# A change to a kernel

A Trainium2 kernel in raw Bass. Each change is traced through the code before it is run; then its result is given, and at the end why.

## The inputs

From the reference program:

~~~python
D_MODEL = 2048
BATCH = 1
SEQ = 256
DEPTH = 1
EPS = 1e-6
ROPE_THETA = 10000.0
Q_BLOCK = 128
MLA_HEADS = 8
MLA_Q_RANK = 768
MLA_KV_RANK = 512
MLA_NOPE = 128
MLA_ROPE = 64
MLA_V = 128
MLA_QK = MLA_NOPE + MLA_ROPE
DIFF_HEADS = 8
DIFF_HD = 64
DIFF_VD = 2 * DIFF_HD
PEER_HEADS = 8
PEER_NKEYS = 128
PEER_EXPERTS = PEER_NKEYS * PEER_NKEYS
PEER_QDIM = 256
PEER_HALF = PEER_QDIM // 2
PEER_TOPK = 16
PEER_CHUNK = 128
OFF_CQ = 0
OFF_CKV = OFF_CQ + MLA_Q_RANK
OFF_KR = OFF_CKV + MLA_KV_RANK
OFF_DQ = OFF_KR + MLA_ROPE
OFF_DK = OFF_DQ + DIFF_HEADS * 2 * DIFF_HD
OFF_DV = OFF_DK + DIFF_HEADS * 2 * DIFF_HD
OFF_GATE = OFF_DV + DIFF_HEADS * DIFF_VD
IN_COLS = OFF_GATE + 2 * D_MODEL
DEPTH_2 = 2
RET_HEADS = 4
RET_HEAD_DIM = D_MODEL // 2 // RET_HEADS
RET_WIDTH = RET_HEADS * RET_HEAD_DIM
CONV_WIDTH = D_MODEL - RET_WIDTH
CONV_K = 3
RET_CHUNK = 128
EVEN_IN = 4 * RET_WIDTH + 4 * CONV_WIDTH
ATTN_HEAD_DIM = 64
ATTN_Q_HEADS = D_MODEL // ATTN_HEAD_DIM
WINDOW = 128
def setup_inputs(seed=0):
    out = dict(first_inputs(seed))
    for name, value in second_inputs(seed + 1).items():
        if name != "x":
            out[name + "_2"] = value
    return out
def setup_inputs(seed=0):
    import zlib
    import numpy as np
    out = dict(_drawn_inputs(seed))
    spreads = {}
    factors = {'b_gate': 4.206,
     'g_cq': 5.305,
     'g_ckv': 3.95,
     'od_norm_w_2': 8.0,
     'od_q_norm_w_2': 8.0,
     'od_k_norm_w_2': 8.0,
     'od_sinks_2': 56.242}
    for name, (base, spread) in spreads.items():
        noise = np.random.default_rng([zlib.crc32(name.encode()), seed]).standard_normal(out[name].shape)
        drawn = base * np.exp(spread * noise) if base else spread * noise
        out[name] = __import__('jax').numpy.asarray(drawn.astype(out[name].dtype))
    for name, factor in factors.items():
        out[name] = (out[name] * factor).astype(out[name].dtype)
    return out
~~~

## The kernel

This version passes the check below. Parts that the changes do not touch are left out, as marked.

~~~python
from contextlib import ExitStack
import concourse.bass as bass
from concourse import mybir
import numpy as np
P = 128
T = 256
D = 2048
F32, F32R, U32 = mybir.dt.float32, mybir.dt.float32r, mybir.dt.uint32
ALU, ACT, AX = mybir.AluOpType, mybir.ActivationFunctionType, mybir.AxisListType
EPS = 1e-6
RAW_SLOTS = 4
DEEP_FROM = {4: 4, 5: 5, 6: 72, 7: 73}
# ... lines 13 to 19 left out
QR, KVR = 768, 512
MLA_SCALE = float(NOPE + ROPE) ** -0.5
DIFF_SCALE = float(64) ** -0.5
LAMBDA_INIT = 0.2
NKEYS, TOPK = 128, 16
H_PEER = 8
RH, RD = 4, 256
AH, AKV, AD = 32, 4, 64
STREAM = [("w_narrow", 8), ("w_att", 64), ("w_gate", 64), ("w_uq", 9), ("w_ukv", 8), ("w_ob", 16), ("w_oa", 16),
          ("w_out", 32), ("w_qp", 32), ("w_u", 256), ("w_v", 256), ("w_ein", 128), ("w_eout", 32),
          ("w_oin", 72), ("w_oout", 32)]
FIRST = {}
_n = 0
for _name, _count in STREAM:
    FIRST[_name] = _n
    _n += _count
N_BLOCKS = _n
GEMMS = {"w_narrow": (1, 8), "w_att": (8, 8), "w_gate": (8, 8), "w_uq": (3, 3), "w_ukv": (4, 2), "w_oa": (4, 4),
         "w_ob": (4, 4), "w_out": (4, 8), "w_qp": (4, 8), "w_ein": (16, 8), "w_eout": (4, 8), "w_oin": (9, 8),
         "w_oout": (4, 8)}
N_EXPERT_TILES = 128
DENSE, TAIL = 192, 64
TAIL_STEPS = H_PEER * TOPK // 2
TAIL_PARTS = 2 * TAIL_STEPS
TAIL_BATCH, TAIL_AHEAD = 8, 12
TAIL_FIRST = 6
ROW_FROM = {3: 28, 4: 29, 5: 30, 6: 31}
ROW_TILE = 23
X2_FROM = 76
EARLY_GROUPS, EARLY_SLOTS = 20, 5
EARLY_TILE = N_EXPERT_TILES - EARLY_GROUPS
V_ORDER = [252, 254, 253, 255]
ROW_SLOTS = 3
N_CELLS = 128 * 128 * DENSE
EVEN_ORDER = [0, 1, 2, 3, 4, 5, 10, 11, 12, 13, 8, 9, 14, 15, 6, 7]
ROUTE_TILES = 88
ROUTE_PAIR, ROUTE_NEXT, ROUTE_ASK = 33, 50, 27
def route_slot(g, step):
    if g == 0:
        return 17 + step
    return 51 + ROUTE_NEXT * (g - 1) + step * (ROUTE_NEXT - 2) // ROUTE_PAIR
GATE_GROUP, GATE_SLOTS = 4, 8
def tail_tile(m):
    return TAIL_FIRST + m * (N_EXPERT_TILES - 2 - TAIL_FIRST) // TAIL_PARTS
def row_slots():
    last = {s: -1 for s in range(ROW_SLOTS)}
    slots, uses, before = [], [], []
    count = [0] * (ROW_SLOTS + len(ROW_FROM))
    for m in range(TAIL_PARTS):
        last.update({n: -1 for n, first in ROW_FROM.items() if first == m})
        s = min(last, key=lambda n: last[n])
        count[s] += 1
        slots.append(s)
        uses.append(count[s])
        before.append(last[s])
        last[s] = m
# ... lines 76 to 81 stand in the diff
HOME_QP = [4, 5, 6, 7, 0, 1, 2, 3]
QP_BANKS = [(0, 1, 6, 7), (2, 3, 4, 5)]
LATE = {"merged": {2: 6, 3: 7}, "h2": {1: 6, 2: 7}, "even": {3: 2, 4: 3}, "h4": {1: 6, 2: 7}, "o3": {3: 6, 4: 7}}
def raw_slots():
    last = {s: None for s in range(RAW_SLOTS)}
    order, slots, uses, before = None, [], [], []
    count = [0] * (RAW_SLOTS + len(DEEP_FROM))
    for g in range(N_BLOCKS):
        v = g - FIRST["w_v"]
        if v < 0:
            s = g % RAW_SLOTS
        elif v < 2 * N_EXPERT_TILES:
            last.update({n: None for n, first in DEEP_FROM.items() if first == v})
            s = min(last, key=lambda n: -1 if last[n] is None else last[n])
        else:
            order = order or sorted(range(RAW_SLOTS), key=lambda n: last[n])
            s = order[(g - FIRST["w_ein"]) % RAW_SLOTS]
        count[s] += 1
        slots.append(s)
        uses.append(count[s])
        before.append(last[s])
        last[s] = g
    return slots, uses, before
RAW_SLOT, RAW_USE, RAW_LAST = raw_slots()
def home(name, q):
    return HOME[name][q] if name in HOME else q
def qp_tile(k):
    return 2 * HOME_QP[k // 2] + k % 2
FIRST_CHUNK = {}
_n = 0
for _name, _ in STREAM:
    FIRST_CHUNK[_name] = _n
    _n += GEMMS[_name][0] if _name in GEMMS else (N_EXPERT_TILES if _name == "w_u" else 0)
class Count:
    def __init__(self):
        self.n = 0
    def next(self, k=1):
        self.n += k
        return self.n
def build(nc, a, out, x2_dram, gates_dram):
    with ExitStack() as ctx:
        def sb(name, cols, dt=F32):
            return ctx.enter_context(nc.sbuf_tensor(name, [P, cols], dt))
        def sem(name):
            return ctx.enter_context(nc.semaphore(name))
        u_low_t = [sb(f"u_low{s}", T) for s in range(2)]
        rstd_row = sb("rstd_row", T)
        iota = sb("iota", P)
        gain = sb("gain", 80)
        iota16 = sb("iota16", 16)
        raw = [sb(f"raw{s}", BLOCK) for s in range(RAW_SLOTS)]
        hi = [sb(f"hi{s}", BLOCK, F32R) for s in range(SPLIT_SLOTS)]
        lo = [sb(f"lo{s}", BLOCK, F32R) for s in range(SPLIT_SLOTS)]
        w_t = [sb(f"w_both{s}", 2 * T, F32R) for s in range(2)]
        w_hi = [v[:, 0:DENSE] for v in w_t]
        w_lo = [v[:, T:T + DENSE] for v in w_t]
# ... lines 138 to 274 left out
        bank = [ctx.enter_context(nc.psum_tensor(f"bank{b}", [P, 512], F32)) for b in range(8)]
# ... lines 276 to 279 left out
        x3_in = sem("x3_in")
# ... lines 281 to 288 left out
        turn_out = sem("turn_out")
# ... lines 290 to 324 left out
        shifted = sem("shifted")
        tail_part = sem("tail_part")
# ... lines 327 to 346 left out
        def _(sp):
# ... lines 348 to 390 left out
            for name, n in STREAM:
# ... lines 392 to 411 left out
                if name == "w_ein":
# ... lines 413 to 435 left out
        def _(gp):
# ... lines 437 to 536 left out
            gp.wait_ge(block_used, 2 * FIRST["w_ein"])
            row("g_final", G_FINAL, 7)
            gp.wait_ge(x3_in, 8)
# ... lines 540 to 581 left out
        TURNS = {
# ... lines 583 to 593 left out
            "h3": [cols(X3, k) for k in range(16)],
# ... lines 595 to 606 left out
        def _(pe):
# ... lines 608 to 653 left out
            def feeder(name, wait, lead=LEAD):
                todo = list(enumerate(pairs(name)))
                def feed(q):
                    while todo and todo[0][0] < q + lead:
                        j, pair = todo.pop(0)
                        wait(j)
                        turn_pair(pair)
                return feed
# ... lines 662 to 751 left out
            gemm_chunk("w_narrow", 0, None, 0, width=320, first_wait=turned_from(turns.n), feed=feeder("h1", x_there, 2))
# ... lines 753 to 882 left out
                g = FIRST_CHUNK["w_u"] + j
                if i is None and j < 2:
                    pe.wait_ge(qpt_out, 4 * 3)
                else:
                    pe.wait_ge(added, j - 1 if i is None else i * 4 + (j - 1))
                for q in range(2):
                    b = FIRST["w_u"] + 2 * j + q
                    h_, l_ = hi[b % 2], lo[b % 2]
                    for half in range(2):
                        there = 2 * b + half + 1
                        tiles = range(4 * half, 4 * half + 4)
                        pe.wait_ge(hi_ready, there if i is None else i * 16 + there)
                        for kk in tiles:
                            high_by_tokens(bank[6 + g % 2], h_, slice(kk * P, kk * P + P), 8 * q + kk, 8 * q + kk == 0)
                        pe.wait_ge(lo_ready, there if i is None else i * 16 + there)
                        for kk in tiles:
                            mm = low_by_tokens(bank[6 + g % 2], l_, slice(kk * P, kk * P + P), 8 * q + kk,
                                               8 * q + kk == 15)
                        mm.then_inc(block_used, 1)
                    if i is None:
                        beside_qp(32 + 2 * j + q)
            for j in range(ROUTE_TILES):
                expert_u(j, None)
            with pe.Fori(0, (N_EXPERT_TILES - ROUTE_TILES) // 4) as i:
                for j in range(4):
                    expert_u(ROUTE_TILES + j, i)
            def expert_v(j, q, b, i, first, last):
                if q == 0:
                    pe.wait_ge(wlo_ready, j + 1 if i is None else i * 2 + (j + 1))
                h_, l_ = hi[b % 2], lo[b % 2]
                w_first = [w_hi[j % 2][:, 0:P], w_lo[j % 2][:, 0:P]]
                w_rest = w_rest_both[j % 2]
                acc = [[bank[4 * t + 2 * q + n][:, :] for t in range(2)] for n in range(2)]
                s = [slice(n * W, n * W + W) for n in range(2)]
                there = 2 * b if i is None else i * 8 + 2 * b
                for n in range(2):
                    pe.wait_ge(hi_ready, there + n + 1)
                    if first and q == 1 and n == 0:
                        pe.wait_ge(added, N_EXPERT_TILES)
                    pe.matmul(acc[n][0], w_first[0], h_[:, s[n]], start=first, stop=False)
                    pe.matmul(acc[n][0], w_first[1], h_[:, s[n]], start=False, stop=False)
                    pe.matmul(acc[n][1], w_rest, h_[:, s[n]], start=first, stop=False)
                pe.wait_ge(lo_ready, there + 2)
                for n in range(2):
                    pe.matmul(acc[n][0], w_first[0], l_[:, s[n]], start=False, stop=last)
                    pe.matmul(acc[n][1], w_rest, l_[:, s[n]], start=False, stop=last).then_inc(block_used, 1)
            pe.wait_ge(score_out, 8)
            for j in range(2):
                for q in range(2):
                    expert_v(j, q, FIRST["w_v"] + 2 * j + q, None, j == 0, False)
            with pe.Fori(1, N_EXPERT_TILES // 2 - 1) as i:
                for j in range(2):
                    for q in range(2):
                        expert_v(j, q, FIRST["w_v"] + 2 * j + q, i, False, False)
            for k in range(4):
                j, q = divmod(V_ORDER[k], 2)
# ... lines 939 to 945 stand in the diff
                else:
                    pe.wait_ge(turn_out, turns.n)
                for o, k0, q0, n in ((0, 0, 0, 256), (256, 128, 128, 128)):
                    for j in range(2):
                        mm = pe.matmul(bank[4 + h % 2][:, o:o + n], T2[:, 8 + 2 * h + j, k0:k0 + 128],
                                       T2[:, 2 * h + j, q0:q0 + n], start=j == 0, stop=j == 1)
                mm.then_inc(ret_mm, 1)
            def ret_values(h):
                pe.wait_ge(ret_s, h + 1)
                if h >= 2:
                    pe.wait_ge(ret_out, h - 1)
                s, dst = ST[h % 2], bank[6 + h % 2]
                v = [P2[:, t, 2048 + h * RD:2048 + (h + 1) * RD] for t in range(2)]
                pe.matmul(dst[:, 0:256], s[:, 0:128], v[0], start=True, stop=True)
                pe.matmul(dst[:, 256:512], s[:, 128:256], v[0], start=True, stop=False)
                pe.matmul(dst[:, 256:512], s[:, 256:384], v[1], start=False, stop=True).then_inc(ret_o, 1)
            def beside_ein(slot):
                if slot in (13, 40, 70):
                    pe.wait_ge(tm_ready, ready.next())
                if 13 <= slot < 21:
                    turn_pair(pairs("ret")[slot - 13])
                if 23 <= slot < 33 and slot % 2 == 1:
                    h = (slot - 23) // 2
                    if h < RH:
                        ret_scores(h)
                    if h >= 1:
                        ret_values(h - 1)
                if 40 <= slot < 44:
                    turn_pair(pairs("conv_z")[slot - 40])
                if 70 <= slot < 74:
                    turn_pair(pairs("conv_g")[slot - 70])
                if slot == 78:
                    pe.wait_ge(tm_ready, ready.next())
# ... lines 979 to 985 stand in the diff
                    pe.wait_ge(tm_ready, ready.next())
            def even_parts(q):
                if q < 4:
                    pe.wait_ge(conv_lo, q + 1)
                else:
                    pe.wait_ge(turn_out, first_even + q - 3)
            def x4_there(j):
                pe.wait_ge(chunk_out, FIRST_CHUNK["w_eout"] + j // 2 + 1)
            def beside_eout(slot):
                if 24 <= slot < 30:
                    x4_there(slot - 24)
                    turn_pair(pairs("h4")[slot - 24])
            gemm("w_eout", tail=4, beside=beside_eout, first_wait=even_parts, feed=late_feeder("even", even_there))
            first_h4 = turns.n - 6
            scores, turn_probs, values = attention_steps(2)
            qk_turns = Count()
            def turn_qk(pair):
                n = qk_turns.next()
                if n > 1:
                    pe.wait_ge(qk_taken, n - 1)
                for k, tile in enumerate(pair):
                    for t in range(2):
                        mm = pe.transpose(bank[7][:, k * T + t * P:k * T + t * P + P], tile[t], ident[:, :])
                mm.then_inc(qk_turned, 1)
            def beside_oin(slot):
                if slot in (16, 17):
                    if slot == 16:
                        pe.wait_ge(tm_ready, ready.next())
                    turn_qk(pairs("swa")[8 + slot - 16])
                g, part = divmod(slot - 16, 8)
                if 0 <= g < AKV and part in (4, 5):
                    if part == 4:
                        pe.wait_ge(tm_ready, ready.next())
                    turn_qk(pairs("swa")[2 * g + part - 4])
                u = slot - 23
                if 0 <= u < AH:
                    if u % 8 == 0:
                        pe.wait_ge(qk_taken, 2 + 2 * (u // 8 + 1))
                    scores(u)
                if 0 <= u - 3 < AH:
                    turn_probs(u - 3)
                if 0 <= u - 5 < AH:
                    values(u - 5)
                if 65 <= slot < 71:
                    if slot % 2 == 1:
                        pe.wait_ge(tm_ready, ready.next())
                    turn_pair(pairs("o3")[slot - 65])
            gemm("w_oin", tail=9, beside=beside_oin, first_wait=turned_from(first_h4), feed=late_feeder("h4", x4_there))
            first_o3 = turns.n - 6
            def o3_there(j):
                if j == 6:
                    pe.wait_ge(tm_ready, ready.next())
            gemm("w_oout", first_wait=turned_from(first_o3), feed=late_feeder("o3", o3_there))
        @block.scalar
        def _(act):
            steps = Count()
# ... lines 1042 to 1087 left out
            def gain_pair(name, g, j):
                n = turns.next()
                act.wait_ge(turned, n)
                for e in range(2):
                    k = 2 * home(name, j) + e
                    ins = act.activation(xt_hi[:, k], bank[4 + n % 2][:, e * T:e * T + T], ACT.Copy,
                                         scale=gain[:, g + 2 * j + e:g + 2 * j + e + 1])
                ins.then_inc(turn_hi, 1)
# ... lines 1096 to 1101 left out
            def whole(give, lead=LEAD):
                def feed(q):
                    for j in range(0 if q < 0 else min(8, lead + q), min(8, lead + q + 1)):
                        give(j)
                return feed
# ... lines 1107 to 1184 left out
            gemm("w_narrow", feed=whole(lambda j: gain_pair("w_narrow", G_H1, j), 2))
# ... lines 1186 to 1242 left out
            def beside_out(slot):
                if slot in (9, 17, 25):
                    square_x2(slot // 8 - 1)
                if 25 <= slot < 31:
                    gain_pair("w_out", G_H2, slot - 25)
# ... lines 1248 to 1266 left out
            gemm("w_qp", tail=4, beside=beside_qp, feed=late("h2", lambda j: gain_pair("w_out", G_H2, j)))
# ... lines 1268 to 1276 left out
            tail_tiles = gates_dram.rearrange("a p c -> (a p c)")[N_CELLS:N_CELLS + 128 * 128 * TAIL]\
                .rearrange("(p j t) -> p j t", p=P, j=N_EXPERT_TILES)
            def gelu(j, i=None):
                k = j // 2
                if i is None:
                    if k >= 2:
                        act.wait_ge(tail_saved[k % 2], 16 * (k // 2))
                    act.wait_ge(added, j + 1)
                    dst = gall_cols[:, j * DENSE:(j + 1) * DENSE]
                else:
                    act.wait_ge(tail_saved[k % 2], i * 16 + 16 * (k // 2))
                    act.wait_ge(added, i * 4 + (j + 1))
                    dst = gall_cols[:, bass.ds(i * (4 * DENSE) + j * DENSE, DENSE)]
                act.activation(STAGE[k % 2][:, j % 2], u_low[j % 2][:, DENSE:T], ACT.Gelu_apprx_tanh)
                act.activation(dst, u_low[j % 2][:, 0:DENSE], ACT.Gelu_apprx_tanh).then_inc(chunk_out, 1)
            def save_tail(k, i=None):
                act.wait_ge(chunk_out, FIRST_CHUNK["w_u"] + (2 * k + 2 if i is None else i * 4 + (2 * k + 2)))
                dst = tail_tiles[:, 2 * k:2 * k + 2] if i is None else tail_tiles[:, bass.ds(i * 4 + 2 * k, 2)]
                act.dma_start(dst, STAGE[k % 2]).then_inc(tail_saved[k % 2], 16)
            def tile_u(j, i=None):
                b = FIRST["w_u"] + 1 + 2 * j
                split(b, i, 8)
                if j % 2 == 1 and (i is not None or j > 1):
                    save_tail((j - 3) // 2, i)
                if i is None:
                    beside_qp(32 + 2 * j)
                if i is not None or j > 0:
                    take_low(j - 1, i)
                split(b + 1, i, 8)
                if i is None:
                    beside_qp(32 + 2 * j + 1)
                if i is not None or j > 0:
                    gelu(j - 1, i)
            for j in range(ROUTE_TILES):
                tile_u(j)
            with act.Fori(0, (N_EXPERT_TILES - ROUTE_TILES) // 4) as i:
                for j in range(4):
                    tile_u(ROUTE_TILES + j, i)
            def high_weights(j):
                if j >= 2:
                    act.wait_ge(block_used, 2 * (FIRST["w_v"] + 2 * (j - 1)))
                act.wait_ge(gated, j // GATE_GROUP + 1)
                act.activation(w_hi[j % 2], GALL[:, j], ACT.Copy).then_inc(whi_ready, 1)
                act.activation(w_rest_hi[j % 2], GALL[:, j, P:DENSE], ACT.Copy).then_inc(whi_ready, 1)
            def shift_rest(n):
                s = slice(n * W, n * W + W)
                act.activation(SHIFTED[0:TAIL, s], bank[4 + n][TAIL:P, :], ACT.Copy).then_inc(shifted, 1)
            def split_v(j):
                b = FIRST["w_v"] + 2 * j + 1
                if j == N_EXPERT_TILES - 2:
                    high_weights(j + 1)
                split(b)
                if j < N_EXPERT_TILES - 2:
                    high_weights(j + 1)
                if j == N_EXPERT_TILES - 1:
                    act.wait_ge(block_used, 2 * (FIRST["w_ein"] - 2))
# ... lines 1333 to 1340 stand in the diff
                if j == N_EXPERT_TILES - 1:
                    act.wait_ge(rows_used, TAIL_PARTS)
                    act.activation(SHIFTED[TAIL:P], ACC[0:TAIL], ACT.Copy).then_inc(shifted, 1)
                split_v(j)
            def silu(v, n):
                act.wait_ge(chunk_out, n + 1)
                act.activation(v, v, ACT.Silu).then_inc(act_out, 1)
            def beside_ein(slot):
                if slot == 36:
                    group_root(ss2[:, 0:8], root[:, 0:8], RD)
                if slot in (65, 66):
                    silu(P2[:, slot - 65, 7168:8192], FIRST_CHUNK["w_ein"] + 13)
                if slot == 75:
                    silu(P2[:, :, 3072:3584], FIRST_CHUNK["w_ein"] + 14)
                if slot == 73:
                    for pair in pairs("ret") + pairs("conv_z") + pairs("conv_g"):
                        turns.next()
                if 73 <= slot < 77:
                    j = slot - 73
                    act.wait_ge(conv_ready, 2 * j + 2)
                    act.wait_ge(block_used, 2 * (FIRST["w_ein"] + 120 + j + 1))
                    act.activation(xt_hi[:, 2 * j:2 * j + 2], T2[:, 8 + 2 * j:10 + 2 * j], ACT.Copy).then_inc(conv_hi, 1)
                if slot == 79:
                    plain_pair("w_eout", 4)
            def head_ein(slot):
                if slot in (0, 1):
                    shift_rest(2 + slot)
                if 2 <= slot < 10:
                    n, t = divmod(slot - 2, 2)
                    act.wait_ge(x3_in, max(2 * n + 2, 4))
                    square(X3[:, t, n * W:n * W + W], JUNK_E[:, t, 0:W], ssq[:, 4 * t + n:4 * t + n + 1])
                if slot == 11:
                    group_root(ss[:, 0:2], root[:, 0:2], D)
                if slot in (15, 16):
                    if slot == 15:
                        act.wait_ge(act_in, gives.next())
                    square(X3[:, slot - 15], JUNK_E[:, slot - 15], ssq[:, slot - 7:slot - 6])
# ... lines 1378 to 1384 stand in the diff
                if q == 0:
                    silu(P2[:, :, 3584:4096], FIRST_CHUNK["w_ein"] + 15)
                if q in LATE["even"]:
                    plain_pair("w_eout", 4 + LATE["even"][q])
            def square_x4(c):
                act.wait_ge(chunk_out, FIRST_CHUNK["w_eout"] + c + 1)
                for t in range(2):
                    square(X3[:, t, c * W:c * W + W], JUNK3[:, t], ssq[:, 4 * t + c:4 * t + c + 1])
            def beside_eout(slot):
                if slot in (9, 17, 25):
                    square_x4(slot // 8 - 1)
                if 25 <= slot < 31:
                    gain_pair("w_oin", G_H4, slot - 25)
            gemm("w_eout", tail=4, beside=beside_eout, feed=feed_even)
            exp, take = attention_steps(2)
            def beside_oin(slot):
                if 0 <= slot - 27 < AH:
                    take(slot - 27)
                if 0 <= slot - 25 < AH:
                    exp(slot - 25)
                if slot == 1:
                    square_x4(3)
                if slot == 4:
                    group_root(ss[:, 0:2], root[:, 0:2], D)
                if slot == 8:
                    act.wait_ge(chunk_out, FIRST_CHUNK["w_oin"] + 1)
                    for t in range(2):
                        act.activation(SQ3[:, t, 0:256], P3[:, t, 2048:2304], ACT.Square).then_inc(sq_ready, 1)
                if slot == 10:
                    group_root(ss3[:, :, 32:36], rt3[:, :, 32:36], AD)
                g, part = divmod(slot - 16, 8)
                if 0 <= g < AKV and part == 0:
                    act.wait_ge(chunk_out, FIRST_CHUNK["w_oin"] + g + 2)
                    for t in range(2):
                        act.activation(SQ3[:, t], P3[:, t, 512 * g:512 * g + 512], ACT.Square).then_inc(sq_ready, 1)
                if 0 <= g < AKV and part == 2:
                    group_root(ss3[:, :, 8 * g:8 * g + 8], rt3[:, :, 8 * g:8 * g + 8], AD)
                if slot in (61, 62, 66):
                    c = {61: 5, 62: 6, 66: 7}[slot]
                    silu(P3[:, :, 512 * c:512 * c + 512], FIRST_CHUNK["w_oin"] + c)
                if 66 <= slot < 72:
                    plain_pair("w_oout", slot - 66)
            gemm("w_oin", tail=9, beside=beside_oin, feed=late("h4", lambda j: gain_pair("w_oin", G_H4, j)))
            def feed_o3(q):
                if q == 0:
                    silu(P3[:, :, 4096:4608], FIRST_CHUNK["w_oin"] + 8)
                if q in LATE["o3"]:
                    plain_pair("w_oout", LATE["o3"][q])
            gemm("w_oout", feed=feed_o3)
            act.wait_ge(last_out, 2)
            act.dma_start(out[P:2 * P, 3 * W:4 * W], X3[:, 1, 3 * W:4 * W]).then_inc(out_saved, 16)
        @block.vector
        def _(dve):
            steps = Count()
            turns = Count()
            roots = Count()
# ... lines 1441 to 1502 left out
            def gain_pair(name, g, j):
                n = turns.next()
                dve.wait_ge(turn_hi, n_hi.next())
                for e in range(2):
                    k = 2 * home(name, j) + e
                    ins = dve.scalar_tensor_tensor(out=xt_lo[:, k], in0=bank[4 + n % 2][:, e * T:e * T + T],
                                                   scalar=gain[:, g + 2 * j + e:g + 2 * j + e + 1],
                                                   in1=xt_hi[:, k].bitcast(F32), op0=ALU.mult, op1=ALU.subtract)
                ins.then_inc(turn_out, 1)
            def whole(give, lead=LEAD):
                def feed(q):
                    for j in range(0 if q < 0 else min(8, lead + q), min(8, lead + q + 1)):
                        give(j)
                return feed
# ... lines 1517 to 1627 left out
            gemm("w_narrow", lambda c, i, t, acc: dve.tensor_copy(CQV[:, t, 512:832], acc[:, 0:320]),
                 feed=whole(lambda j: gain_pair("w_narrow", G_H1, j), 2))
            def head_att(slot):
                if slot == 2:
                    dve.wait_ge(gains_turned, 2)
                    done(dve.tensor_copy(gain[:, 16:80], bank[7][:, 0:64]))
                    done(dve.tensor_tensor(gain[:, G_E:G_E + 16], gain[:, G_E:G_E + 16], gain[:, G_F:G_F + 16], ALU.mult))
# ... lines 1635 to 1807 left out
            def beside_out(slot):
                if 25 <= slot < 31:
                    gain_pair("w_out", G_H2, slot - 25)
# ... lines 1811 to 1964 left out
            for slot in range(32):
                split(FIRST["w_qp"] + 1 + slot)
                if slot in LATE["h2"]:
                    gain_pair("w_out", G_H2, LATE["h2"][slot])
# ... lines 1969 to 1981 left out
                    add_u(b // 2 - 1)
                beside_qp(32 + b)
                beside_route(32 + b)
            with dve.Fori(0, (EARLY_TILE - ROUTE_TILES) // 4) as i:
                for n in range(8):
                    split(FIRST["w_u"] + 1 + 2 * ROUTE_TILES + n, i, 8)
                    if n % 2 == 0:
                        add_u(ROUTE_TILES - 1 + n // 2, i)
            for j in range(EARLY_TILE, N_EXPERT_TILES):
                split(FIRST["w_u"] + 1 + 2 * j)
                add_u(j - 1)
                split(FIRST["w_u"] + 2 + 2 * j)
                gate(j - EARLY_TILE)
            def low_weights(j):
                dve.wait_ge(whi_ready, 2 * j + 2)
                dve.tensor_tensor(w_lo[j % 2], GALL[:, j], w_hi[j % 2].bitcast(F32), ALU.subtract)\
                   .then_inc(wlo_ready, 1)
            def weigh(k):
                dve.wait_ge(elems_in[k], 16 * TAIL_BATCH)
                c = slice(k * TAIL_BATCH, (k + 1) * TAIL_BATCH)
                dve.tensor_tensor(TAIL_W[:, c], TAIL_W[:, c], TAIL_A[:, c], ALU.mult).then_inc(weighed, 1)
            def add_rows(m):
                i, part = divmod(m, 2)
                if m % (2 * TAIL_BATCH) == 0:
                    weigh(i // TAIL_BATCH)
                    dve.wait_ge(weighed, i // TAIL_BATCH + 1)
                if m == 0:
                    dve.wait_ge(acc_zeroed, 1)
                    dve.wait_ge(acc_in, 16)
                if m >= 2:
                    dve.wait_ge(rows_used, m - 1)
                dve.wait_ge(rows_in[ROW_SLOT[m]], 16 * ROW_USE[m])
                s = ACC[:, part * BLOCK:part * BLOCK + BLOCK]
                dve.scalar_tensor_tensor(out=s, in0=ROWS[ROW_SLOT[m]], scalar=TAIL_W[:, i:i + 1], in1=s,
                                         op0=ALU.mult, op1=ALU.add).then_inc(rows_used, 1)
            low_weights(0)
            add_u(N_EXPERT_TILES - 1)
            def add_first(n):
                s = slice(n * W, n * W + W)
                dve.tensor_tensor(X3[:, 0, s], bank[n][:, :], H2[:, 0, s], ALU.add).then_inc(x3_in, 1)
            def add_rest(n):
                s = slice(n * W, n * W + W)
                if n == 0:
                    dve.wait_ge(shifted, 1)
                dve.tensor_tensor(ACC[0:TAIL, s], bank[4 + n][0:TAIL, :], H2[0:TAIL, 1, s], ALU.add).then_inc(tail_part, 1)
            def add_shifted(n):
                s = slice(n * W, n * W + W)
                dve.wait_ge(shifted, n + 2)
                dve.wait_ge(tail_part, n + 1)
                dve.tensor_tensor(X3[:, 1, s], ACC[:, s], SHIFTED[:, s], ALU.add).then_inc(x3_in, 1)
            m = 0
            for j in range(N_EXPERT_TILES):
                b = FIRST["w_v"] + 2 * j + 1
                if j == N_EXPERT_TILES - 2:
                    low_weights(j + 1)
                if j == N_EXPERT_TILES - 1:
# ... lines 2038 to 2045 stand in the diff
                n = j // GATE_GROUP + 1
                if j % GATE_GROUP == 1 and EARLY_GROUPS <= n < N_EXPERT_TILES // GATE_GROUP:
                    gate(n)
                if j == N_EXPERT_TILES - 1:
                    add_shifted(0)
                    add_rest(1)
                    add_shifted(1)
                split(b + 1, parts=1 if j + 1 < N_EXPERT_TILES else 2)
                while m < TAIL_PARTS and tail_tile(m) <= j:
                    add_rows(m)
                    m += 1
            def ret_take(h):
                dve.wait_ge(ret_o, h + 1)
                for t in range(2):
                    ins = dve.tensor_copy(O2[:, t, h * RD:(h + 1) * RD], bank[6 + h % 2][:, t * RD:(t + 1) * RD])
                ins.then_inc(ret_out, 1)
            sq2 = SCR2[:, 0:2048].rearrange("p (n d) -> p n d", n=8)
            o8 = O2.rearrange("p t (h d) -> p (t h) d", h=4)
            def beside_ein(slot):
                if slot == 0:
                    dve.wait_ge(chunk_out, FIRST_CHUNK["w_ein"] + 6)
                    dve.wait_ge(side[6], SIDE_N[6])
                if slot < 12:
                    t, part = divmod(slot, 6)
                    q = heads(P2[:, t, 0:2048], 8)
                    h = RD // 2
                    c = COS2[:, t].unsqueeze(1).to_broadcast([P, 8, h])
                    s = SIN2[:, t].unsqueeze(1).to_broadcast([P, 8, h])
                    if part == 0:
                        dve.tensor_tensor(sq2[:, :, 0:h], q[:, :, h:RD], s, ALU.mult)
                    if part == 1:
                        done(dve.tensor_tensor(sq2[:, :, h:RD], q[:, :, 0:h], s, ALU.mult))
                    if part == 2:
                        dve.tensor_tensor(q[:, :, 0:h], q[:, :, 0:h], c, ALU.mult)
                    if part == 3:
                        done(dve.tensor_tensor(q[:, :, h:RD], q[:, :, h:RD], c, ALU.mult))
                    if part == 4:
                        dve.tensor_tensor(q[:, :, 0:h], q[:, :, 0:h], sq2[:, :, 0:h], ALU.subtract)
                    if part == 5:
                        done(dve.tensor_tensor(q[:, :, h:RD], q[:, :, h:RD], sq2[:, :, h:RD], ALU.add))
                if slot == 12:
                    ready()
                if 14 <= slot < 22:
                    turn_take("ret", T2, slot - 14)
                if 24 <= slot < 32 and slot % 2 == 0:
                    h = (slot - 24) // 2
                    dve.wait_ge(ret_mm, h + 1)
                    if h >= 2:
                        dve.wait_ge(ret_o, h - 1)
                    dve.scalar_tensor_tensor(out=ST[h % 2], in0=bank[4 + h % 2][:, 0:384], scalar=float(RD) ** -0.5,
                                             in1=DECAY[:, h], op0=ALU.mult, op1=ALU.mult).then_inc(ret_s, 1)
                if 26 <= slot < 34 and slot % 2 == 0:
                    ret_take((slot - 26) // 2)
                if slot == 33:
                    dve.wait_ge(ret_out, RH)
                    done(dve.tensor_tensor(sq2, o8, o8, ALU.mult))
# ... lines 2102 to 2110 left out
                if slot in (36, 38):
                    t = slot // 2 - 18
                    dve.wait_ge(chunk_out, FIRST_CHUNK["w_ein"] + 10)
# ... lines 2114 to 2138 left out
                    dve.wait_ge(act_out, gives.next())
                    done(mul(P2[:, slot - 67, 4096:5120], P2[:, slot - 67, 7168:8192]))
                if slot == 69:
                    ready()
                if 71 <= slot < 75:
                    n = turns.next()
                    j = slot - 71
                    dve.wait_ge(turned, n)
                    for e in range(2):
                        k = 2 * j + e
                        ins = dve.tensor_tensor(T2[:, 8 + k], T2[:, k], bank[4 + n % 2][:, e * T:e * T + T], ALU.mult)
                        ins.then_inc(conv_ready, 1)
                    dve.wait_ge(conv_ready, 2 * j + 2)
                    dve.sem_inc(turn_out, 1)
                if 74 <= slot < 78:
                    j = slot - 74
                    dve.wait_ge(conv_hi, j + 1)
                    dve.tensor_tensor(xt_lo[:, 2 * j:2 * j + 2], T2[:, 8 + 2 * j:10 + 2 * j],
                                      xt_hi[:, 2 * j:2 * j + 2].bitcast(F32), ALU.subtract).then_inc(conv_lo, 1)
                if slot == 77:
                    dve.wait_ge(act_out, gives.next())
                    done(mul(O2[:, :, 0:512], P2[:, :, 3072:3584]))
                    ready()
                if slot == 79:
                    plain_pair("w_eout", 4)
            def head_ein(slot):
                if slot == 0:
                    dve.wait_ge(block_used, 2 * FIRST["w_ein"])
                if slot in (0, 1):
                    add_first(2 + slot)
                    add_rest(2 + slot)
                    add_shifted(2 + slot)
                if slot == 10:
                    sum_squares(2 + 8 + 8)
                    dve.wait_ge(side[7], SIDE_N[7])
                if 10 <= slot < 14:
                    t, half = divmod(slot - 10, 2)
                    v = X3[:, t, 1024 * half:1024 * half + 1024]
                    done(mul(v, G_FINAL[:, 1024 * half:1024 * half + 1024]))
                if slot == 13:
                    root_to(rs_f)
                    dve.sem_inc(act_in, 1)
                if slot == 18:
                    dve.wait_ge(squared, 2 + 8 + 8 + 2)
                    done(dve.tensor_tensor(ss[:, 0:2], ssq[:, 8:10], rs_f, ALU.mult))
                    done(dve.tensor_tensor(ss[:, 0:2], ss[:, 0:2], rs_f, ALU.mult))
                    dve.sem_inc(norm_in, 1)
                if slot == 21:
                    root_to(rs_e)
                    done(dve.tensor_tensor(rs_e, rs_e, rs_f, ALU.mult))
                if slot in (21, 22):
                    t = slot - 21
                    v = P2[:, t, 0:1024]
                    done(dve.tensor_scalar(v, v, rs_e[:, t:t + 1], None, ALU.mult))
            def take_ein(c, i, t, acc):
                dst = P2[:, t, span(EVEN_ORDER[c], None)] if i is None else P2[:, t, span(c, i)]
                if c < 2 and i is None:
# ... lines 2196 to 2202 stand in the diff
                if q == 1:
                    dve.wait_ge(act_out, gives.next())
                    done(mul(O2[:, :, 512:1024], P2[:, :, 3584:4096]))
                    ready()
                    dve.sem_inc(region_free, 1)
                if q in LATE["even"]:
                    plain_pair("w_eout", 4 + LATE["even"][q])
            add_x3 = lambda c, i, t, acc: dve.tensor_tensor(X3[:, t, span(c, i)], acc[:, :], X3[:, t, span(c, i)],
                                                            ALU.add)
            def beside_eout(slot):
                if 25 <= slot < 31:
                    gain_pair("w_oin", G_H4, slot - 25)
            gemm("w_eout", lambda c, i, t, acc: dve.scalar_tensor_tensor(
                out=X3[:, t, span(c, i)], in0=X3[:, t, span(c, i)], scalar=rs_f[:, t:t + 1], in1=acc[:, :],
                op0=ALU.mult, op1=ALU.add), tail=4, beside=beside_eout,
                feed=feed_even)
            mask, take = attention_steps(2)
            qk_turns = Count()
            norm3 = float(AD) ** -0.5
            def take_qk(j):
                n = qk_turns.next()
                dve.wait_ge(qk_turned, n)
                if j >= 8:
                    g = 2 * (j - 8)
                    k = bank[7][:, :].rearrange("p (g t) -> p g t", g=2)
                    dve.tensor_copy(KZ3[0:64, g:g + 2, 0], k[0:64])
                    dve.tensor_copy(KZ3[64:128, g:g + 2, 1], k[64:128]).then_inc(qk_taken, 1)
                    return
                dve.tensor_copy(T3[:, 2 * j:2 * j + 2].rearrange("p a b -> p (a b)"), bank[7][:, :]).then_inc(qk_taken, 1)
            def turned_half(v, rot, sin, n):
                dve.tensor_tensor(rot[:, :, 0:32], v[:, :, 32:64], sin[:, 0:32].unsqueeze(1).to_broadcast([P, n, 32]),
                                  ALU.mult)
                return dve.tensor_tensor(rot[:, :, 32:64], v[:, :, 0:32],
                                         sin[:, 32:64].unsqueeze(1).to_broadcast([P, n, 32]), ALU.mult)
            def beside_oin(slot):
                if 0 <= slot - 24 < AH:
                    mask(slot - 24)
                if 0 <= slot - 29 < AH:
                    take(slot - 29)
                if slot == 3:
                    sum_squares(2 + 8 + 8 + 2 + 8)
                if slot == 6:
                    root_to(rs_h4)
                if slot == 4:
                    dve.wait_ge(side[9], SIDE_N[9])
                    for g64, cos, sin in ((QN, COSQ, SINQ), (KN, COSK, SINK)):
                        g2 = g64.unsqueeze(1)
                        dve.tensor_tensor(cos, COS3, g2.to_broadcast([P, 2, 64]), ALU.mult)
                        dve.tensor_tensor(sin[:, :, 0:32], SIN3[:, :, 0:32], g2[:, :, 32:64].to_broadcast([P, 2, 32]),
                                          ALU.mult)
                        ins = dve.tensor_tensor(sin[:, :, 32:64], SIN3[:, :, 32:64],
                                                g2[:, :, 0:32].to_broadcast([P, 2, 32]), ALU.mult)
                    done(ins)
                if slot == 7:
                    dve.memset(KZ3[64:128, :, 0], 0.0)
                    done(dve.memset(KZ3[0:64, :, 1], 0.0))
# ... lines 2259 to 2321 left out
            gemm("w_oin", take_oin, tail=9, beside=beside_oin, feed=late("h4", lambda j: gain_pair("w_oin", G_H4, j)))
# ... lines 2323 to 2361 left out
def prepare(v):
# ... lines 2363 to 2368 left out
    a = {
# ... lines 2370 to 2374 left out
        "w_ein": _chunks(_blocks(v["ev_w_in_2"][0]), EVEN_ORDER), "w_eout": _blocks(v["ev_w_out_2"][0]),
# ... lines 2376 to 2402 left out
~~~

## The check

Each version is built for the chip and then run in the instruction-level simulator with its race detector on. The run must end, and the outputs must be finite and agree with the reference within bounds. A version can fail by a data race, a semaphore race, a deadlock, NaN or inf, wrong values, a read of memory that it has not written, or a refusal by the build. The simulator fills memory that was never written with NaN and refuses most reads of bytes that still belong to an earlier tile. The race detector takes semaphore waits and drains, with what follows from them, as order. Queue order serves between TensorE's matmuls and transposes, except in the row-tile case below; on another engine it does not order a compute instruction's write after an earlier compute instruction's read, whatever the distance. It also counts as data races, when nothing orders them, two engines on one PSUM bank and 32-partition quadrant, reads included; two matmuls from different row tiles of one tiling mode into one bank and quadrant; and two Pool instructions in which different Q7 cores both read or both write the same 16 partitions, the cores being counted from each operand's start partition. A wait on an engine's compute instruction covers its earlier compute instructions. Most reads of SBUF or PSUM bytes last written under another tensor's name are refused, padding included.

## Change 1, to the kernel above

~~~diff
--- before.py
+++ after.py
@@ -76,6 +76,7 @@
     return slots, uses, before
 ROW_SLOT, ROW_USE, ROW_LAST = row_slots()
 LEAD = 3
+EIN_LEAD = 2
 G_H1, G_H2, G_E, G_H4, G_F = range(0, 80, 16)
 OIN_ORDER = [4, 0, 1, 2, 3, 5, 6, 7, 8]
 HOME = {"w_ukv": [3, 4], "w_ob": [0, 1, 2, 5], "w_out": [4, 5, 6, 7, 0, 1, 2, 3]}
@@ -939,7 +940,10 @@
                 expert_v(j, q, FIRST["w_v"] + 2 * N_EXPERT_TILES - 4 + k, None, False, j == N_EXPERT_TILES - 1)
             def x3_there(j):
                 if j % 2 == 0:
-                    pe.wait_ge(x3_in, max(j + 2, 4))
+                    pe.wait_ge(x3_in, {0: 3, 2: 4, 4: 6, 6: 8}[j])
+                if j == 0:
+                    pe.wait_ge(tail_part, 2)
+                    pe.wait_ge(shifted, 3)
             def ret_scores(h):
                 if h >= 2:
                     pe.wait_ge(ret_s, h - 1)
@@ -979,7 +983,7 @@
                 if slot >= 78:
                     turn_pair(pairs("even")[slot - 78])
             gemm("w_ein", head=2, tail=10, beside=beside_ein, first_wait=turned_from(turns.n),
-                 feed=feeder("h3", x3_there))
+                 feed=feeder("h3", x3_there, EIN_LEAD))
             first_even = turns.n - 2
             def even_there(j):
                 if j == 2:
@@ -1333,8 +1337,8 @@
                     for n in range(2):
                         shift_rest(n)
                 split(b + 1)
+            high_weights(0)
             take_low(N_EXPERT_TILES - 1)
-            high_weights(0)
             gelu(N_EXPERT_TILES - 1)
             save_tail(N_EXPERT_TILES // 2 - 1)
             for j in range(N_EXPERT_TILES):
@@ -1378,7 +1382,7 @@
                 if slot == 19:
                     group_root(ss[:, 0:2], root[:, 0:2], D)
             gemm("w_ein", head=4, tail=10, beside=beside_ein, beside_head=head_ein,
-                 feed=whole(lambda j: gain_pair("w_ein", G_E, j)))
+                 feed=whole(lambda j: gain_pair("w_ein", G_E, j), EIN_LEAD))
             def feed_even(q):
                 if q == -1:
                     plain_pair("w_eout", 5)
@@ -2038,8 +2042,8 @@
                     dve.wait_ge(block_used, 2 * (FIRST["w_ein"] - 2))
                     dve.wait_ge(side[5], SIDE_N[5])
                     add_first(0)
+                    add_rest(0)
                     add_first(1)
-                    add_rest(0)
                 split(b, parts=1)
                 if j < N_EXPERT_TILES - 2:
                     low_weights(j + 1)
@@ -2196,7 +2200,7 @@
                     return dve.tensor_copy(dst, acc[:, :])
                 return dve.tensor_scalar(dst, acc[:, :], rs_e[:, t:t + 1], None, ALU.mult)
             gemm("w_ein", take_ein, head=4, tail=10, beside=beside_ein, beside_head=head_ein,
-                 feed=whole(lambda j: gain_pair("w_ein", G_E, j)))
+                 feed=whole(lambda j: gain_pair("w_ein", G_E, j), EIN_LEAD))
             def feed_even(q):
                 if q == -1:
                     plain_pair("w_eout", 5)
~~~

### Trace

1. Hunks in order.
- `EIN_LEAD = 2` is added.
- PE `x3_there`: the j=0 threshold on `x3_in` goes from 4 to 3, with new waits `tail_part` 2 and `shifted` 3. Thresholds for j=2, 4, 6 are 4, 6, 8.
- PE, ScalarE and VectorE `w_ein` feeds: lead 3 becomes 2.
- ScalarE: `high_weights(0)` moves above `take_low(127)`, touching `w_hi[0]`, `w_rest_hi[0]`, `GALL[:, 0]`, `gated` and `whi_ready`.
- VectorE: `add_rest(0)` moves above `add_first(1)`, touching banks 1 and 4 and `ACC[0:64, 0:512]`.

2. `x3_in` counts on VectorE: `add_first(0)` gives 1, `add_first(1)` 2, `add_shifted(0)` 3 and `add_shifted(1)` 4. Head slot 0 gives 5 and 6, slot 1 gives 7 and 8. Only `add_first` and `add_shifted` increment it, so the moved `add_rest(0)` leaves these numbers alone.

3. Does threshold 3 cover the data of pairs 0 and 1? Pair j holds tiles 2j and 2j+1, columns 256j to 256j+255, so these pairs read columns 0 to 511. `X3[:, 0, 0:512]` is written at count 1 and `X3[:, 1, 0:512]` at count 3. Pairs 2 and 3 read 512 to 1023, covered at 4. Pairs 4 and 6 wait for 6 and 8, the same as `max(j + 2, 4)`.

4. Are the transpose banks free? `gain_pair` reads `bank[4 + n % 2]`, so turns write banks 4 and 5. Their readers are `add_rest(0)`, `add_rest(1)` and the two `shift_rest` calls. `tail_part` 2 means both `add_rest` calls are complete. `shifted` is 1 after the `SHIFTED[TAIL:P]` copy, 2 after `shift_rest(0)` and 3 after `shift_rest(1)`. Both new thresholds cover all readers. The Trainium skill's PSUM page makes any two engines on one bank and quadrant a collision, and without these waits count 3 would leave bank 5 open. They close it.

5. Banks 0 and 1: count 3 still includes both `add_first` calls. Readers of banks 2, 3, 6 and 7 come at head slots 0 and 1, after count 4 in both versions. The matmul side of `gemm` is left out, but its pair 0 operand also needs VectorE's `gain_pair`, which follows `add_shifted(1)` in VectorE program order, so no later gemm step gains freedom over those banks.

6. Can ScalarE now write `xt_hi` pair 0 or 1 while `add_shifted(1)` reads ACC or SHIFTED columns 512 to 1023? The layout is left out. The old lead wrote pairs 0 to 2 before `add_shifted(2)` read columns 1024 and up. A contiguous overlay putting columns 512 to 1023 under pair 0 or 1 would have put some later columns under those old writes. The printed order argues against it.

7. Feed counts. ScalarE and VectorE `feed(-1)` give `range(0, 2)`, `feed(0)` gives 2, and `feed(5)` gives 7. PE `feed(0)` turns 0 and 1, `feed(1)` turns 2, and `feed(6)` turns 7. All eight are given in the same order on three engines. `w_narrow` uses the same pairing with lead 2. Pair 4 moves from `feed(1)` to `feed(2)` on the consumers, leaving more room after head slot 0, so a cycle through `x3_in` 6 does not form. Pair 6 likewise follows slot 1.

8. PE waiting for `tail_part` 2: `add_rest(1)` follows `add_shifted(0)`, which needs `shifted` 2. ScalarE gives this after block_used `2 * (FIRST["w_ein"] - 2)`. The last two blocks are q=1, which PE issues without these waits. The chain ends.

9. VectorE swap: `add_rest(0)` waits `shifted` 1, which needs `rows_used` 128. `tail_tile(127)` is 6 + 127*120//128 = 125, so every row is added before j=127. `add_first(1)` is merely later. Bank 4 is finished by the block_used wait; `add_rest(0)` reads partitions 0-63 and `shift_rest(0)` 64-127, different quadrants. The ACC read precedes the ACC write through `shifted` 1.

10. `high_weights(0)` waits `gated` 1. VectorE calls `gate(0)` at tile 108, well before and without needing `take_low(127)`. `GALL[:, 0]` is tile 0 while `gelu(127)` writes tile 127's columns. `low_weights(0)` waits `whi_ready` 2 and precedes `add_u(127)`; the earlier copy only shortens that wait. PE then waits `wlo_ready`. The printed u-phase matmuls name no `w_t`; other overlays are left out.

11. Forecast: the riskiest new access is the first transpose into banks 4 and 5 at count 3. `pe.wait_ge(tail_part, 2)` and `pe.wait_ge(shifted, 3)` close it. What remains is hidden layout only, so a pass is expected.

Verdict before the run: it passes the check (chance of passing: 88 in 100).

### Result

The version passed the check.

## Why change 1 passed

A near version failed with a data race:

~~~text
PsumBankConflict: PSUM bank conflict (core 0): PE WRITE(bank5) and the earlier DVE READ(bank5) both use PSUM bank 5, partitions 0-31, and nothing orders them: the earlier instruction is DVE instruction #2713 and engine PE is only synchronized with DVE instructions through #2712.
Prior Instruction I-27872 : DVE TensorTensor out=[dt.float32@hall_set+25088:[[32768, 64], [1, 512]]] in=[dt.float32@bank5_set:[[512, 64], [1, 512]], dt.float32@hall_set+8704:[[32768, 64], [1, 512]]] op=AluOpType.add  update:S[tail_part]++1
[cut]
~~~

From that version to this one:

~~~diff
--- before.py
+++ after.py
@@ -942,6 +942,7 @@
                 if j % 2 == 0:
                     pe.wait_ge(x3_in, {0: 3, 2: 4, 4: 6, 6: 8}[j])
-                if j == 1:
+                if j == 0:
                     pe.wait_ge(tail_part, 2)
+                    pe.wait_ge(shifted, 3)
             def ret_scores(h):
                 if h >= 2:
~~~

The weakest place is the first transpose of the `h3` feed. Turns alternate between banks 4 and 5 (`bank[4 + n % 2]`), and both banks still hold results read by `add_rest` and `shift_rest`. With the lower threshold, pair 0 waits for `x3_in` 3, given by `add_shifted(0)`. `add_rest(1)` is the next VectorE compute instruction and reads `bank[5][0:64]`, so count 3 does not cover it.

The near version held `tail_part` 2 back until `j == 1`. Its message says this: PE writes bank 5 while synchronized with VectorE only through #2712, and #2713 is the add that reads bank 5 and updates `tail_part`. Pair 0 therefore goes to bank 5. This version waits `tail_part` 2 at `j == 0`, which covers that read.

`pe.wait_ge(shifted, 3)` covers the ScalarE read of bank 5, partitions 64 to 127, in `shift_rest(1)`. The message names only the VectorE pair, so a race from omitting this second wait alone is not run. The old threshold 4 covered both reads, because `add_shifted(1)` itself waits `shifted` 3 and `tail_part` 2.

The deciding rule is one bank and 32-partition quadrant for two engines only in order. The message, the check and the Trainium skill's PSUM page agree on it, reads included.

The trace in hindsight. The forecast was right. Step 4 decided it: "without these waits count 3 would leave bank 5 open" is what the near version's run shows for the VectorE read. Recounted: `tail_part` is 2 after `add_rest(1)`, `shifted` is 3 after `shift_rest(1)`, and `tail_tile(127)` is 6 + 119 = 125.

Step 6 rested on the left-out layout and `gemm` body and closed by inference; step 5 leaned on that body, and step 10 left other overlays open. The pass settles these doubts for the simulator's check only, and nothing on the chip.

To carry over. When a wait threshold is lowered so that a PE transpose starts earlier, list every engine's last read of the bank the first transpose takes, and check that a wait placed before that very transpose covers each one.
